# A change to a kernel

A Trainium2 kernel in raw Bass. Each change is traced through the code before it is run; then its result is given, and at the end why.

## The inputs

From the reference program:

~~~python
D_MODEL = 1024
BATCH = 1
SEQ = 512
DEPTH = 2
CHUNK = 64
Q_BLOCK = 128
EPS = 1e-6
SSD_HEAD_DIM = 64
SSD_WIDTH = D_MODEL // 2
SSD_HEADS = SSD_WIDTH // SSD_HEAD_DIM
SSD_GROUPS = 2
SSD_STATE = 64
CONV_WIDTH = 4
XBC_WIDTH = SSD_WIDTH + 2 * SSD_GROUPS * SSD_STATE
POOL_WINDOWS = (2, 4, 8, 16)
POOL_GROUPS = len(POOL_WINDOWS)
POOL_WIDTH = D_MODEL // 4
POOL_GROUP_DIM = POOL_WIDTH // POOL_GROUPS
SB_HEAD_DIM = 64
SB_WIDTH = D_MODEL // 4
SB_HEADS = SB_WIDTH // SB_HEAD_DIM
MIX_WIDTH = SSD_WIDTH + POOL_WIDTH + SB_WIDTH
IN_WIDTH = SSD_WIDTH + XBC_WIDTH + SSD_HEADS + POOL_WIDTH + 3 * SB_WIDTH
PEER_HEADS = 8
PEER_TOPK = 16
N_KEYS = 128
N_EXPERTS = N_KEYS * N_KEYS
PEER_QDIM = 256
PEER_HALF = PEER_QDIM // 2
PEER_BLOCK = 128
kernel_name = "hybrid_ssd_pool_stickbreak_peer"
_drawn_inputs = setup_inputs
def setup_inputs(seed: int = 0):
    key = jax.random.key(seed)
    ks = jax.random.split(key, 22)
    L, D = DEPTH, D_MODEL
    f32 = jnp.float32
    nrm = jax.random.normal
    dt0 = jnp.exp(jax.random.uniform(ks[9], (L, SSD_HEADS), f32,
                                     float(np.log(1e-3)), float(np.log(1e-1))))
    return {
        'x': nrm(ks[0], (BATCH, SEQ, D), f32),
        'c': nrm(ks[1], (BATCH, D), f32),
        'ada_w': nrm(ks[2], (L, D, 6 * D), f32) * (0.5 * D ** -0.5),
        'ada_b': nrm(ks[3], (L, 6 * D), f32) * 0.01,
        'mix_norm_g': 1.0 + 0.05 * nrm(ks[4], (L, D), f32),
        'ffn_norm_g': 1.0 + 0.05 * nrm(ks[5], (L, D), f32),
        'w_in': nrm(ks[6], (L, D, IN_WIDTH), f32) * D ** -0.5,
        'conv_w': nrm(ks[7], (L, CONV_WIDTH, XBC_WIDTH), f32) * CONV_WIDTH ** -0.5,
        'conv_b': nrm(ks[8], (L, XBC_WIDTH), f32) * 0.01,
        'dt_bias': dt0 + jnp.log(-jnp.expm1(-dt0)),
        'a_log': jnp.log(jax.random.uniform(ks[10], (L, SSD_HEADS), f32, 1.0, 16.0)),
        'd_skip': 1.0 + 0.05 * nrm(ks[11], (L, SSD_HEADS), f32),
        'ssd_norm_g': 1.0 + 0.05 * nrm(ks[12], (L, SSD_WIDTH), f32),
        'pool_w': nrm(ks[13], (L, POOL_GROUPS, POOL_GROUP_DIM, POOL_GROUP_DIM), f32) * POOL_GROUP_DIM ** -0.5,
        'pool_scale': 1.0 + 0.1 * nrm(ks[14], (L, POOL_WIDTH), f32),
        'w_out': nrm(ks[15], (L, MIX_WIDTH, D), f32) * MIX_WIDTH ** -0.5,
        'peer_wq': nrm(ks[16], (L, D, PEER_HEADS * PEER_QDIM), f32) * D ** -0.5,
        'peer_keys': nrm(ks[17], (L, PEER_HEADS, 2, N_KEYS, PEER_HALF), f32) * PEER_HALF ** -0.5,
        'peer_u': nrm(ks[18], (L, N_EXPERTS, D), f32) * D ** -0.5,
        'peer_v': nrm(ks[19], (L, N_EXPERTS, D), f32),
        'final_norm_g': 1.0 + 0.05 * nrm(ks[20], (D,), f32),
    }
def setup_inputs(seed=0):
    import zlib
    import numpy as np
    out = dict(_drawn_inputs(seed))
    spreads = {}
    factors = {'conv_b': 3.489}
    for name, (base, spread) in spreads.items():
        noise = np.random.default_rng([zlib.crc32(name.encode()), seed]).standard_normal(out[name].shape)
        drawn = base * np.exp(spread * noise) if base else spread * noise
        out[name] = jnp.asarray(drawn.astype(out[name].dtype))
    for name, factor in factors.items():
        out[name] = (out[name] * factor).astype(out[name].dtype)
    return out
~~~

## The kernel

This version passes the check below. Parts that the changes do not touch are left out, as marked.

~~~python
from contextlib import ExitStack
import concourse.bass as bass
from concourse import mybir
F32 = mybir.dt.float32
F32R = mybir.dt.float32r
F16 = mybir.dt.float16
BF16 = mybir.dt.bfloat16
U32 = mybir.dt.uint32
ALU = mybir.AluOpType
ACT = mybir.ActivationFunctionType
AX = mybir.AxisListType
P = 128
# ... lines 13 to 15 left out
T = 512
NT = T // P
EPS = 1e-6
HEADS = 8
HD = 64
SB_HEADS = 4
XS0, B0, C0, XP0, Z0, Q0, K0, V0 = 0, 4, 5, 6, 8, 12, 13, 14
PAIR = 4
# ... lines 24 to 27 left out
N_Q = 16
N_KEYS = 128
OUT0 = N_IN
WQ0 = OUT0 + N_OUT
U0 = WQ0 + N_Q
EV0 = U0 + N_KEYS
# ... lines 34 to 40 left out
ADA_GROUPS = ADA_COLS // T
# ... lines 42 to 44 left out
FIRST_ADA = (0, 2, 1, 4, 3, 6, 5, 7)
assert sorted(FIRST_ADA) == list(range(KT))
SEGS = 16
PH = 8
TOPK = 16
HK = PH * TOPK
# ... lines 51 to 55 left out
EXTRA = 32
SLOTS = P // EXTRA
TG = P + EXTRA
TD = T - TG
RAWS = 3
GROUP = 4
GROUPS = N_KEYS // GROUP
GKEPT = 2
GWIDE = 64
GSTORED = 4
GCHUNK = (TD - GKEPT * GWIDE) // GSTORED
GSPILL = GSTORED * GCHUNK
QUAD = 4
QUADS = TD // QUAD
CHUNK_FIRST = [c * GCHUNK // QUAD for c in range(GSTORED)] + [(GSPILL + c * GWIDE) // QUAD for c in range(GKEPT + 1)]
assert GCHUNK % QUAD == 0 and GSPILL + GKEPT * GWIDE == TD and CHUNK_FIRST[-1] == QUADS
def chunk_of(q):
    c = max(c for c in range(GSTORED + GKEPT) if CHUNK_FIRST[c] <= q)
    return c, q - CHUNK_FIRST[c]
# ... lines 75 to 89 stand in the diff
def quads_of(n):
# ... lines 91 to 100 stand in the diff
    return [(c, part) for c in range(GSTORED) for part in range(STORES)
            if CHUNK_FIRST[c + 1] - 1 in quads_of(n - part)]
assert sum(len(stores_of(n)) for n in range(N_KEYS)) == GSTORED * STORES
HELD = GROUP
# ... lines 105 to 108 left out
UG = HK + EXTRA
GATHERS = 2 * UG
EARLY_GATHERS = (0, 6, 7, 7)
EARLY = sum(EARLY_GATHERS)
AHEAD = 30
AHEAD_SLOTS = 12
AHEAD_FROM = 4
AHEAD_SET = 4
POOL_GATHER_AT = [11, 12, 13, 14, 15, 16, 17, 18, 19, 20, 21, 22, 23, 24, 25, 26, 27, 28, 29, 30, 31, 33, 34, 35, 37, 38]
U_GATHERS = [0] * N_KEYS
# ... lines 119 to 129 stand in the diff
PARAMS = [("ada_b", 48), ("g_mix", KT), ("g_ffn", KT), ("conv_w", 24), ("conv_b", 6), ("ssd_g", 4),
          ("pool_scale", 2), ("d_skip", 4), ("dt_bias", HEADS), ("a_log", HEADS),
          ("w_dt", KT * HEADS), ("pool_w", 2 * P)]
PCOL = {}
_c = 0
for _n, _w in PARAMS:
    PCOL[_n] = (_c, _w)
# ... lines 137 to 142 left out
assert [c for n in range(N_Q - 1) for c in chunks_of(n)] == list(range(GAP_ADA, ADA_CHUNKS))
# ... lines 144 to 151 left out
class Steps:
    def __init__(self, eng, sem, settled=None):
        self.eng, self.sem, self.settled, self.n = eng, sem, settled, 0
    def settle(self):
        self.eng.sem_inc(self.settled, 1)
    def mark(self, ins):
        ins.then_inc(self.sem, 1)
        self.n += 1
        return self.n
    def link(self, ins):
        ins.then_inc(self.sem, 1)
        self.n += 1
        self.eng.wait_ge(self.sem, self.n)
def build(nc, xT, cT, final_g, adaw, wst, params, keysT, u_0, u_1, v_0, v_1, g_dram, a_dram, outT):
    u_rows, v_rows = (u_0, u_1), (v_0, v_1)
    ctx = ExitStack()
    with ctx:
        def sb(name, shape, dt=F32, where=ctx):
            return where.enter_context(nc.sbuf_tensor(name, shape, dt))
        def sem(name):
            return ctx.enter_context(nc.semaphore(name))
# ... lines 173 to 177 left out
        iota = sb("iota", [P, P])
# ... lines 179 to 278 left out
        arg.append(raw_rows[:, 0:WA])
        zs += [raw_rows[:, WA:2 * WA], raw_rows[:, 2 * WA:3 * WA]]
        nlk.append(pj[:, Z0:Z0 + 4, :].rearrange("p a t -> p (a t)")[:, 0:WA])
# ... lines 282 to 287 left out
            return tile.rearrange("p (a b) -> p a b", b=2 * P)[:, 0:5:2, 0:P], tile[:, O4[3]:O4[3] + P]
        router = ExitStack()
        sb("r_pad", [P, N_IN * PJW], where=router)
        sb("r_h32", [P, KT * T], where=router)
# ... lines 292 to 298 stand in the diff
        topi = sb("topi", [P, NT, SEGS, TOPK], where=router)
        act_out = sb("act_out", [P, 2, 2, TD], where=router)
        ring = sb("ring", [P, RING, D], where=router)
        coef = sb("coef", [P, 2, TD], where=router)
        sb("r_coef", [P, D - 2 * TD], where=router)
        gidx = sb("gidx", [P, UG], U32, where=router)
        ggate = sb("ggate", [P, UG], where=router)
        gact = sb("gact", [P, UG], where=router)
        gcoef = sb("gcoef", [P, UG], where=router)
        router.close()
        r2 = ExitStack()
        i16 = sb("i16", [P, 2, NT, TOPK], U32, where=r2)
# ... lines 311 to 315 left out
        bestp = sb("bestp", [P, PH, TOPK], U32, where=r2)
        posu = sb("posu", [P, 2, HK], U32, where=r2)
        pick = sb("pick", [P, HK, TOPK], where=r2)
        route = sb("route", [P, 3, HK], where=r2)
# ... lines 320 to 343 stand in the diff
            return stages[:, c % 2, :, :].rearrange("p e t -> p (e t)")[:, 0:N_KEYS * GCHUNK].rearrange("p (e t) -> p e t", e=N_KEYS)
        ex = ExitStack()
        gates = [sb(f"gates{s}", [P, GSTORED, GROUP, GCHUNK], where=ex) for s in range(2)]
        sb("ex_to_gates", [P, 18432 - 2 * GSTORED * GROUP * GCHUNK], where=ex)
        act_in = [sb(f"act_in{s}", [P, 2, 2, TD], where=ex) for s in range(2)]
        c_hi_first = sb("c_hi_first", [P, 2, TD], F32R, where=ex)
        c_lo_first = sb("c_lo_first", [P, 1, TD], F32R, where=ex)
# ... lines 351 to 367 left out
        bank = [banks[:, i, :] for i in range(8)]
# ... lines 369 to 461 left out
        s_scv = sem("key_scores_taken")
        s_shift = sem("gate_exponent_ready")
        s_gexp = sem("gate_exp_ready")
# ... lines 465 to 471 stand in the diff
        s_gidx = sem("gather_rows_known")
        s_xtr = sem("extra_rows_spread")
        s_gidx2 = sem("extra_gather_rows_known")
# ... lines 475 to 509 left out
        def _(sp):
            sp.dma_start(cond[:, :], cT).then_inc(s_cin, 16)
            for h in range(2):
                half = slice(h * KT // 2, (h + 1) * KT // 2)
                sp.dma_start(x[:, half, :], xT[:, half, :]).then_inc(s_in[h], 16)
# ... lines 515 to 520 left out
            def store_act(l, p):
                sp.wait_ge(s_taken, l * TAKEN + p * 2 + (U0 + 4))
                sp.dma_start(a_dram[p // 2, :, p % 2, :, :], act_out[:, p % 2, :, :]).then_inc(s_ast[p % 2], 16)
            def load_acts(l, g):
                s = g % 2
                if g >= 3:
                    sp.wait_ge(s_cp, l * N_KEYS + (g - 1) * GROUP)
# ... lines 528 to 530 left out
            def load_gates(l, g):
                s = g % 2
                rows = row_of(g * GROUP)
                if g >= 2:
                    sp.wait_ge(s_cp, l * N_KEYS + (g - 1) * GROUP)
                sp.dma_start(gates[s][:, :, :, :],
                             g_dram[:, :, rows:rows + GROUP, :].rearrange("c p b t -> p c b t")
                             ).then_inc(s_gin[s], 16)
# ... lines 539 to 545 left out
            for l in range(LAYERS):
                for n in range(0 if l > 0 else RAWS, STREAM):
                    if l + 1 < LAYERS and n == U0 + 4:
                        sp.wait_ge(s_rhs, (l + 1) * RHS_PARTS)
                        sp.dma_start(par[:, :], params[l + 1]).then_inc(s_par, 16)
# ... lines 551 to 564 stand in the diff
                    if EV0 + 6 <= n < STREAM - 2 and (n - EV0 + 2) % GROUP == 0:
                        if n > EV0 + 6:
                            load_acts(l, (n - EV0 + 2) // GROUP)
                        load_gates(l, (n - EV0 + 2) // GROUP)
                    load_w(l, n)
                    if U0 + 6 <= n < EV0 + 6 - HELD and n % 2 == 0:
                        store_act(l, (n - U0 - 6) // 2)
# ... lines 572 to 576 left out
        def _(pool):
# ... lines 578 to 610 left out
            def lo(l, n):
# ... lines 612 to 614 left out
                pool.tensor_tensor(w_lo[g % 2][:, :, :].rearrange("p a b -> p (a b)"), w_raw[:, g % RAWS, :],
                                   w_hi[g % 2][:, :, :].rearrange("p a b -> p (a b)").bitcast(F32),
                                   ALU.subtract).then_inc(s_wl, 1)
# ... lines 618 to 647 left out
        def _(act):
            steps = Steps(act, s_act)
            def hi(l, n):
# ... lines 651 to 656 left out
                nc.scalar.activation(w_hi[g % 2][:, :, :].rearrange("p a b -> p (a b)"), w_raw[:, g % RAWS, :],
                                     ACT.Copy).then_inc(s_wh, 1)
            def norm_square(k):
                nc.scalar.activation(h32[:, k, :], x[:, k, :], ACT.Square).then_inc(s_sq, 1)
            def seed_root(psum, c, eps, sem_out):
                steps.link(nc.scalar.activation(nrm[:, 0, c], psum, ACT.Ln, bias=eps))
                nc.scalar.activation(nrm[:, 2, c], nrm[:, 0, c], ACT.Exp, scale=-0.5).then_inc(sem_out, 1)
# ... lines 664 to 673 left out
            def ada_rows(at, i):
# ... lines 675 to 678 left out
                nc.scalar.activation(row_place(n), bank[ADA_BANK[at][i]][:, :], ACT.Copy).then_inc(s_arow, 1)
            act.wait_ge(s_cin, 16)
            nc.scalar.activation(tiny[:, 0, 0:KT], cond[:, :], ACT.Silu).then_inc(s_cond, 1)
            for l in range(LAYERS):
# ... lines 683 to 706 left out
                def att_exps(h):
# ... lines 708 to 713 left out
                    nc.scalar.activation(ez[h % 2][:, :], ez[h % 2][:, :], ACT.Exp, scale=-1.0).then_inc(s_ez, 1)
# ... lines 715 to 717 left out
                def keep_high(h):
                    act.wait_ge(s_nlk, l * 4 + h + 1)
                    nc.scalar.activation(nlk_hi[h][:, :], nlk[h % 2][:, :], ACT.Copy).then_inc(s_nh, 1)
                def tile_copy(n):
                    scale = HD ** -0.5 if n in (Q0, Q0 + PAIR) else 1.0
                    nc.scalar.activation(pj[:, n, PAD:PJW], bank[n % 2][:, :], ACT.Copy, scale=scale).then_inc(s_taken, 1)
                for n in range(N_IN - 1):
# ... lines 725 to 735 left out
                    if n == 2:
                        act.wait_ge(s_dtg, l + 1)
                        nc.scalar.activation(dt_part, bank[4][:, :], ACT.Copy).then_inc(s_dtp, 1)
# ... lines 739 to 765 left out
                nc.scalar.activation(hH[:, 4:6, :], mixed[:, 4:6, :], ACT.Copy).then_inc(s_hh, 1)
                act.wait_ge(s_vt, l + 1)
                for j in range(2):
                    ins = nc.scalar.activation(v_tok[:, :, j * P:(j + 1) * P],
                                               bank[5 + j][:, :].rearrange("p (t c) -> p t c", t=NT), ACT.Copy)
                ins.then_inc(s_vtv, 1)
# ... lines 772 to 774 left out
                for g in range(2):
                    act.wait_ge(s_ymix, l * 2 + g + 1)
                    nc.scalar.activation(hH[:, 2 * g:2 * g + 2, :], mixed[:, 2 * g:2 * g + 2, :], ACT.Copy).then_inc(s_hh, 1)
# ... lines 778 to 789 left out
                nc.scalar.activation(hH[:, 6, :], mixed[:, 6, :], ACT.Copy).then_inc(s_hh, 1)
# ... lines 791 to 796 left out
                nc.scalar.activation(hH[:, 7, :], mixed[:, 7, :], ACT.Copy).then_inc(s_hh, 1)
# ... lines 798 to 800 left out
                for k in range(KT - 1):
                    act.wait_ge(s_taken, l * TAKEN + OUT0 + k + 3)
                    norm_square(k)
                    if k == 3:
                        hi(l, WQ0)
# ... lines 806 to 808 left out
                hi(l, WQ0 + 1)
                normed_hi(l, 1)
                for n in range(N_Q):
                    s = n % 2
                    hi(l, WQ0 + n + 2)
                    act.wait_ge(s_sc, l * N_Q + n + 1)
                    nc.scalar.activation(qT[:, s, :], bank[s][:, :], ACT.Copy).then_inc(s_taken, 1)
                    if n == N_Q - 1:
                        nc.scalar.preload_act_table_set("gelu_and_others")
                    if l == 0 and n in (5, 9):
                        ada_rows(1, (n - 5) // 4)
# ... lines 820 to 825 stand in the diff
                        act.wait_ge(s_ast[p % 2], (l * (GROUPS - 1) + p // 2) * 16)
                    nc.scalar.activation(act_out[:, p % 2, n % 2, :], bank[n % 2][:, 0:TD], ACT.Gelu).then_inc(s_taken, 1)
                    if n == ROW_STOP[3] + 1:
                        act.wait_ge(s_htr2, l + 1)
                        for h in range(2):
                            nc.scalar.activation(htok2[:, h * T:(h + 1) * T], bank[3 + h][:, :], ACT.Copy).then_inc(s_htv, 1)
                    if n in EXP_AT:
                        act.wait_ge(s_shift, l * NT + EXP_AT.index(n) + 1)
                        nc.scalar.activation(bestv[:, :, :], bestv[:, :, :], ACT.Exp).then_inc(s_gexp, 1)
                    for tt in range(2, NT + 1):
                        if n != ROW_STOP[tt] + 1:
# ... lines 837 to 845 stand in the diff
                            act.wait_ge(s_gst[c % 2], (l * (GSTORED // 2) + c // 2) * STORES * 16)
# ... lines 847 to 854 stand in the diff
                        act.wait_ge(s_gv, l * QUADS + CHUNK_FIRST[c + 1] + 2)
                        act.dma_start(g_dram[c][:, e, :].rearrange("p e t -> p (e t)"),
                                      gate_home(c)[:, e, :].rearrange("p e t -> p (e t)")).then_inc(s_gst[c % 2], 16)
                    if n >= N_KEYS - 2:
                        b = n - (N_KEYS - 2)
                        act.wait_ge(s_cp, l * N_KEYS + b + 1)
                        nc.scalar.activation(c_hi[b], coef[:, b, :], ACT.Copy).then_inc(s_chi, 1)
                act.wait_ge(s_gd, l * GATHERS + UG)
                nc.scalar.activation(gcoef[:, :], gact[:, :], ACT.Gelu).then_inc(s_ga, 1)
                for b in range(N_KEYS):
                    if b + 2 < N_KEYS:
                        act.wait_ge(s_cp, l * N_KEYS + b + 3)
                        nc.scalar.activation(c_hi[(b + 2) % GROUP], coef[:, b % 2, :], ACT.Copy).then_inc(s_chi, 1)
                    if b < N_KEYS - 1:
                        hi(l, EV0 + b + 2)
# ... lines 870 to 875 left out
        def _(pe):
            mm = nc.tensor.matmul
# ... lines 878 to 928 left out
            for l in range(LAYERS):
                def ada_chunk(at, c):
# ... lines 931 to 934 left out
                    first, final = 0, KT - 1
                    if n < KT:
                        first, final = FIRST_ADA[0], FIRST_ADA[-1]
# ... lines 938 to 943 left out
                def modulation(at, i, b):
# ... lines 945 to 947 left out
                    for m in range(T // P):
                        ins = mm(out[:, m, :], row_place(n)[:, m * P:(m + 1) * P], ident[:, 0:P:P // ADA_GROUPS], start=True, stop=True)
                    ins.then_inc(s_adam, 1)
# ... lines 951 to 991 left out
                def decay_sums():
                    pe.wait_ge(s_dta, l + 1)
                    mm(bank[5][:, 64:96], tri_le[:, :], tiny[:, 7, :], start=True, stop=True)
                    mm(bank[5][:, 96:128], ones[:, :], tiny[:, 7, :], start=True, stop=True).then_inc(s_acs, 1)
# ... lines 996 to 1128 left out
                def att_sums(h, rows=range(NT)):
# ... lines 1130 to 1134 left out
                    for i in rows:
                        b, o = ATT_BANK[h % 2][i]
                        for j in range(i, NT):
                            sign = neg_ge[:, :] if j == i else neg_ge[:, 0:1].broadcast_to([P, P])
                            out, part = bank[b][:, o + (j - i) * P:o + W4[i]], slice(O4[j], O4[j] + W4[j])
# ... lines 1140 to 1293 left out
                for tt in range(2, NT + 1):
# ... lines 1295 to 1299 left out
                        extra_rhs()
                    route_rows(tt - 1)
                    with pe.Fori(ROW_STOP[tt] // 2 + 1, ROW_STOP[tt + 1] // 2 if tt < NT else GATE0 // 2) as i:
                        for j in range(2):
# ... lines 1304 to 1315 stand in the diff
                    for j in range(tiles):
# ... lines 1317 to 1331 stand in the diff
                    for j in range(2):
                        u_tile(i * 2 + j, j)
                def v_block(b, j, first=False, final=False):
                    pe.wait_ge(s_wh, l * STREAM + b + (EV0 + 1))
                    pe.wait_ge(s_wl, l * STREAM + b + (EV0 + 1))
                    pe.wait_ge(s_coef, l * N_KEYS + b + 1)
                    for k in (2, 3, 4, 5, 6, 7, 0, 1) if first else range(KT):
                        if first and k < 2:
                            pe.wait_ge(s_taken, l * TAKEN + TAKEN + 1 + k)
                        for w, c in ((w_hi, c_hi), (w_hi, c_lo), (w_lo, c_hi)):
                            last = mm(bank[k][:, TG:T], w[j % 2][:, k, :], c[j],
                                      start=(first and w is w_hi and c is c_hi), stop=(final and w is w_lo))
# ... lines 1344 to 1351 left out
                pe.wait_ge(s_gv, l * QUADS + QUADS + 2)
# ... lines 1353 to 1364 left out
        def _(dve):
# ... lines 1366 to 1368 left out
            def lo(l, n):
# ... lines 1370 to 1375 left out
                v.tensor_tensor(w_lo[g % 2][:, :, :].rearrange("p a b -> p (a b)"), w_raw[:, g % RAWS, :],
                                w_hi[g % 2][:, :, :].rearrange("p a b -> p (a b)").bitcast(F32),
                                ALU.subtract).then_inc(s_wl, 1)
# ... lines 1379 to 1382 left out
            def normed(m):
                dve.wait_ge(s_root, m + 1)
                inv_root(bank[3][:, 0:P], D, slice(0, P)).then_inc(s_nroot, 1)
            def modulated(l, which):
# ... lines 1387 to 1394 left out
                for k in range(KT):
                    dve.wait_ge(s_hh, l * HI_PARTS + (which * (KT + 5) + k + 1))
                    v.scalar_tensor_tensor(hL[:, k, :], h32[:, k, :], mod[:, 3 * which, k:k + 1],
                                           hH[:, k, :].bitcast(F32), ALU.add, ALU.subtract).then_inc(s_rhs, 1)
# ... lines 1399 to 1401 left out
            for j, p0, w in ((0, 0, 2), (0, 64, 4), (1, 0, 8), (1, 64, 16)):
                ins = v.tensor_scalar(inv_count[p0:p0 + 64, j, :], inv_count[p0:p0 + 64, j, :], float(w), None, ALU.min)
            ins.then_inc(s_const, 1)
# ... lines 1405 to 1411 left out
            part = [tiny[:, 1 + i, 0:TOPK] for i in range(3)]
# ... lines 1413 to 1430 left out
            for l in range(LAYERS):
# ... lines 1432 to 1442 left out
                for k in range(KT):
                    ins = v.tensor_scalar(h32[:, k, :], h32[:, k, :], mod[:, 0, k:k + 1], None, ALU.add)
                ins.then_inc(s_h32, 1)
# ... lines 1446 to 1484 left out
                def decay_diffs():
# ... lines 1486 to 1488 left out
                    v.tensor_tensor(q(10), bank[5][:, 96:128], q(8), ALU.subtract).then_inc(s_acv, 1)
# ... lines 1490 to 1496 left out
                def cb_masked():
                    for g in range(2):
                        dve.wait_ge(s_cb, l * 2 + g + 1)
                        v.tensor_tensor(cbm[:, g, :, :], bank[5 - 2 * g][:, :].rearrange("p (t c) -> p t c", t=NT),
                                        tri_le[:, :].unsqueeze(1).broadcast_to([P, NT, P]), ALU.mult).then_inc(s_cbv, 1)
# ... lines 1502 to 1518 left out
                def scan_matrix(tt):
# ... lines 1520 to 1523 left out
                    for g in range(2):
                        dve.wait_ge(s_exp, l * 8 + tt * 2 + g + 1)
                        v.tensor_tensor(smat[:, g, :].rearrange("p (h c) -> p h c", h=4),
                                        seg[:, g, :].rearrange("p (h c) -> p h c", h=4),
                                        cbm[:, g, tt, :].unsqueeze(1).broadcast_to([P, 4, P]), ALU.mult).then_inc(s_sm, 1)
                def scan_taken(tt):
                    dve.wait_ge(s_y, l * NT + tt + 1)
                    if tt < NT - 1:
                        for g in range(2):
# ... lines 1533 to 1535 left out
                            if tt == 0:
                                ins = v.tensor_copy(st, gain)
                            else:
                                total = tiny[r, 13, tt * HEADS + 4 * g:tt * HEADS + 4 * g + 4].unsqueeze(2).broadcast_to([64, 4, HD])
                                link(v.tensor_tensor(st, st, total, ALU.mult))
                                ins = v.tensor_tensor(st, st, gain, ALU.add)
                            if g == 1:
                                ins.then_inc(s_st, 1)
                    if tt == 0:
                        v.tensor_copy(y_tok[:, tt, :], bank[3][:, :]).then_inc(s_yv, 1)
                    else:
                        for g in range(2):
                            c = slice(g * 256, (g + 1) * 256)
                            ins = v.tensor_tensor(heads(y_tok[:, tt, c]), heads(bank[4 + g][:, c]),
# ... lines 1550 to 1552 left out
                def zs_from(h, places, rows):
                    for i in rows:
                        b, o = places[i]
                        ins = v.tensor_copy(zs[h][:, O4[i]:O4[i] + W4[i]], bank[b][:, o:o + W4[i]])
# ... lines 1557 to 1561 left out
                for n in range(N_IN):
# ... lines 1563 to 1582 left out
                    if n == 13:
                        dve.wait_ge(s_pm, l + 1)
                        for j in range(2):
                            ins = v.tensor_scalar(mixed[:, 4 + j, :], bank[2 + 4 * j][:, :], pcol("pool_scale")[:, j:j + 1], None, ALU.mult)
                        ins.then_inc(s_pmv, 1)
# ... lines 1588 to 1611 left out
                    if n == 11:
                        link(v.tensor_tensor(pool_a[:, 1, 15:], pool_c[:, 1, 15:], pool_c[:, 1, 7:PJW - 8], ALU.add))
                        for p0, j, src in ((0, 1, pool_c), (64, 1, pool_a)):
                            ins = averaged(p0, j, src)
                        link(ins)
                        v.tensor_tensor(pooled[:, :, :], pooled[:, :, :], xp[:, :, PAD:], ALU.subtract).then_inc(s_pool, 1)
# ... lines 1618 to 1637 left out
                def keep_low(h):
                    dve.wait_ge(s_nh, l * 2 + h - 1)
                    v.tensor_tensor(nlk_lo[h][:, :], nlk[h % 2][:, :], nlk_hi[h][:, :].bitcast(F32), ALU.subtract).then_inc(s_nl, 1)
# ... lines 1641 to 1655 left out
                def y_root():
                    dve.wait_ge(s_yroot, l + 1)
                    inv_root(bank[1][:, 0:2 * P], 2 * P, slice(P, 3 * P)).then_inc(s_ynroot, 1)
                def y_normed(g):
                    dve.wait_ge(s_yrows, l * 2 + g + 1)
                    for j in (2 * g, 2 * g + 1):
                        ins = v.scalar_tensor_tensor(mixed[:, j, :], xbc[:, j, :], ssd_g[:, j:j + 1],
                                                     bank[g][:, :], ALU.mult, ALU.mult)
                    ins.then_inc(s_ymix, 1)
                def mixed_low(part, a, b):
                    dve.wait_ge(s_hh, l * HI_PARTS + (KT + part))
# ... lines 1667 to 1746 left out
                v.tensor_copy(htok2[:, :].rearrange("p (k s j) -> p k s j", k=KT, s=SLOTS),
                              h32[:, :, P:TG].unsqueeze(2).broadcast_to([P, KT, SLOTS, EXTRA])).then_inc(s_hsh, 1)
# ... lines 1749 to 1756 left out
                for n in range(N_Q + 1):
                    first = second = 0
                    if n < N_Q - 1:
                        lo(l, WQ0 + n + 3)
                    if n < N_Q:
                        dve.wait_ge(s_sc, l * N_Q + n + 3)
                        steps.settle()
                        first = mark(each(lambda tt: v.max(topv[:, tt, n, 0:8], scored(n, tt))))
                    if n >= 2:
                        dve.wait_ge(s_dve, listed)
                        first = mark(index_rows(n - 2))
# ... lines 1768 to 1771 left out
                    if n < N_Q:
                        dve.wait_ge(s_dve, first)
# ... lines 1774 to 1790 left out
                def gather_v(k):
                    n = l * GATHERS + UG + k
                    dve.wait_ge(*gather_sem(l, UG + k))
                    row = gather_slot(l, UG + k)
                    acc = vacc if k < HK else vacc2
                    if k in (0, HK):
                        ins = v.tensor_scalar(acc[:, :], row, gcoef[:, k:k + 1], None, ALU.mult)
                    else:
                        dve.wait_ge(s_gd, n)
                        ins = v.scalar_tensor_tensor(acc[:, :], row, gcoef[:, k:k + 1], acc[:, :],
                                                     ALU.mult, ALU.add)
                    ins.then_inc(s_gd, 1)
                def one_hots(q):
# ... lines 1804 to 1825 stand in the diff
                top_at = bank[5][:, HK:HK + PH]
                step_at = bank[5][:, 2 * HK:3 * HK].rearrange("p (h k) -> p h k", h=PH)
                row_at = bank[5][:, 3 * HK:4 * HK].rearrange("p (h k) -> p h k", h=PH)
                full = [P, PH, TOPK, TOPK]
# ... lines 1830 to 1832 left out
                def first_rows(tt):
# ... lines 1834 to 1836 left out
                    link(v.tensor_tensor(step_at[:, :, 1:TOPK], ti[:, :, 0, 1:TOPK], row_at[:, :, 0:TOPK - 1], ALU.subtract))
                    v.tensor_copy(row_at, ti[:, :, 1, :])
                def candidates(tt):
# ... lines 1840 to 1842 left out
                    for a, b, w in PAIR_BOXES:
                        box = [P, PH, b - a, w]
                        ins = v.tensor_tensor(cand[:, :, o:o + (b - a) * w].rearrange("p h (a b) -> p h a b", b=w),
# ... lines 1846 to 1855 left out
                def shifted():
                    link(v.tensor_copy(top_at, bestv[:, :, 0]))
                    v.tensor_tensor(bestv[:, :, :], bestv[:, :, :], top_at.unsqueeze(2).broadcast_to([P, PH, TOPK]),
                                    ALU.subtract).then_inc(s_shift, 1)
# ... lines 1860 to 1873 left out
                def picked(tt, a):
                    at, of, op, rows = ((first_at, pair_start[:, :], ALU.is_ge, step_at),
# ... lines 1876 to 1878 left out
                    for ranks, w in boxes:
                        box = [P, PH, 8, w]
                        ins = v.tensor_tensor(pk4[:, :, ranks, 0:w], by_rank(at)[:, :, ranks].unsqueeze(3).broadcast_to(box),
                                              of[:, 0:w].unsqueeze(1).unsqueeze(1).broadcast_to(box), op)
                    link(ins)
                    for ranks, w in boxes:
                        ins = v.tensor_tensor(pk4[:, :, ranks, 0:w], pk4[:, :, ranks, 0:w],
# ... lines 1886 to 1889 left out
                    for ranks, w in boxes:
                        ins = v.reduce_sum(by_rank(route[:, a, :])[:, :, ranks], pk4[:, :, ranks, 0:w], AX.X)
                    link(ins)
                def gated(tt):
# ... lines 1894 to 1896 left out
                    gate = ggate[:, 0:HK] if tt == 0 else route[:, 2, :]
                    ins = v.tensor_tensor(gate.rearrange("p (h k) -> p h k", h=PH), bestv[:, :, :],
# ... lines 1899 to 1903 left out
                    else:
                        ins.then_inc(s_rt, 1)
# ... lines 1906 to 1941 left out
                def coefs(b):
# ... lines 1943 to 1947 left out
                    if g == 0:
                        dve.wait_ge(s_taken, l * TAKEN + U0 + 2 + e + 1)
# ... lines 1950 to 1954 left out
                    v.tensor_tensor(coef[:, b % 2, 0:GSPILL].rearrange("p (c t) -> p c t", c=GSTORED),
                                    act[:, 0:GSPILL].rearrange("p (c t) -> p c t", c=GSTORED),
                                    gates[s][:, :, j, :], ALU.mult)
                    v.tensor_tensor(coef[:, b % 2, GSPILL:TD].rearrange("p (c t) -> p c t", c=GKEPT),
                                    act[:, GSPILL:TD].rearrange("p (c t) -> p c t", c=GKEPT),
                                    stages[:, :, e, :], ALU.mult).then_inc(s_cp, 1)
                def coef_low(b):
                    dve.wait_ge(s_chi, l * N_KEYS + b + 1)
                    v.tensor_tensor(c_lo[b % GROUP], coef[:, b % 2, :], c_hi[b % GROUP].bitcast(F32),
                                    ALU.subtract).then_inc(s_coef, 1)
                k = EARLY
                assert gathered == EARLY
# ... lines 1967 to 1984 stand in the diff
                        coefs(n - (N_KEYS - 2))
                    lo(l, U0 + n + 2)
                    if n >= N_KEYS - 2:
                        coef_low(n - (N_KEYS - 2))
                assert k == UG
# ... lines 1990 to 2082 left out
~~~

## The check

Each version is built for the chip and then run in the instruction-level simulator with its race detector on. The run must end, and the outputs must be finite and agree with the reference within bounds. A version can fail by a data race, a semaphore race, a deadlock, NaN or inf, wrong values, a read of memory that it has not written, or a refusal by the build. The simulator fills memory that was never written with NaN and refuses most reads of bytes that still belong to an earlier tile.

## Change 1, to the kernel above

~~~diff
--- before.py
+++ after.py
@@ -75,15 +75,18 @@
 ROW_STOP = {2: 20, 3: 28, 4: 38}
 EXP_AT = (6, 13, 21, 30)
 GATE0 = 42
-GATE1 = 102
-GATE_LOOP = 8
-OH_SLOTS = 4
+GATE1 = N_KEYS - 8
+GATE_LOOP = 16
+GATE_LOOPS = 4
+DOUBLE = [*range(7, 72, 8), 75]
+OH_SLOTS = 3
 EXPONENT = 0x7F800000
 MANTISSA = 0x007FFFFF
 GATE_UP = 12
 GATE_ONE = (127 + GATE_UP) << 23
 PARTS_AT = 2 * P - EXTRA
-PARTS1 = GATE0 + 8
+PARTS0 = 28
+assert PARTS_AT - PARTS0 * 4 <= P
 POOL_LO0 = U0 + 2
 GATHER0 = 37
 POOL_LO1 = U0 + GATHER0 + 2
@@ -91,10 +94,9 @@
     if not GATE0 <= n < GATE1:
         return []
     i = n - GATE0
-    first = i // 2 * 3 + i % 2
-    return [q for q in ([first] if i % 2 == 0 else [first, first + 1]) if q < QUADS]
+    first = i + len([d for d in DOUBLE if d < i])
+    return [first, first + 1] if i in DOUBLE else [first]
 assert [q for n in range(N_KEYS) for q in quads_of(n)] == list(range(QUADS))
-assert quads_of(PARTS1 + 1)[-1] * QUAD < PARTS_AT
 STORES = 4
 STORE_KEYS = N_KEYS // STORES
 def stores_of(n):
@@ -119,11 +121,10 @@
 for _n in range(GATHER0, GATE0):
     U_GATHERS[_n] = 2
 assert EARLY + sum(U_GATHERS) == AHEAD and len(POOL_GATHER_AT) <= AHEAD and POOL_GATHER_AT[-1] < GATHER0 + 2
-for _n in range(GATE0, GATE1):
-    U_GATHERS[_n] = 2 if len(quads_of(_n + 1)) < 2 and (_n - GATE0) // 2 % 5 not in (1, 3) else 1
-for _n in range(GATE1, N_KEYS - 1):
-    U_GATHERS[_n] = 2
-U_GATHERS[GATE1 + 1] = 3
+for _n in range(GATE0, N_KEYS - 1):
+    U_GATHERS[_n] = 1 if len(quads_of(_n + 1)) > 1 or _n == N_KEYS - 2 or _n % 2 and _n % 3 and _n + 1 < GATE1 else 2
+for _n in range(N_KEYS - 4, GATE0, -9):
+    U_GATHERS[_n] -= sum(U_GATHERS) > UG - EARLY and U_GATHERS[_n] > 1
 assert sum(U_GATHERS) + EARLY == UG and U_GATHERS[N_KEYS - 1] == 0, (UG - EARLY, sum(U_GATHERS))
 V_GATHERS = [0] + [2 if _b % 4 == 3 or _b in (33, 65, 97) else 1 for _b in range(1, N_KEYS - 1)] + [0]
 assert sum(V_GATHERS) == UG, sum(V_GATHERS)
@@ -292,7 +293,8 @@
         sb("r_nrm", [P, 4 * T], where=router)
         keys = sb("keys", [P, SEGS, N_KEYS], where=router)
         qT = sb("qT", [P, 2, T], where=router)
-        idxT = sb("idxT", [P, 3, TD], where=router)
+        route_at = sb("route_at", [P, QUADS, 2, QUAD, 2], F16, where=router)
+        gate_pow = sb("gate_pow", [P, TD], where=router)
         spread = sb("spread", [P, P], where=router)
         sb("r_idx", [P, 3 * TG - P], where=router)
         topv = sb("topv", [P, NT, SEGS, TOPK], where=router)
@@ -320,24 +322,24 @@
         gsum = sb("gsum", [P, 2, PH], where=r2)
         r2.close()
         r3 = ExitStack()
-        onea = [sb(f"onea{s}", [P, QUAD, 2, P], F16, where=r3) for s in range(2)]
-        oneb = [sb(f"oneb{s}", [P, QUAD, P], BF16, where=r3) for s in range(2)]
-        sb("r3_low", [P, 2048 - 1536], where=r3)
+        sb("r3_gates", [P, GSTORED * GROUP * GCHUNK], where=r3)
+        oneh = [sb("oneh0", [P, 4, QUAD, P], F16, where=r3)]
+        sb("r3_low", [P, 2048 - 1024 - GSTORED * GROUP * GCHUNK], where=r3)
         stages = sb("stages", [P, 2, N_KEYS, GWIDE], where=r3)
         iota16 = sb("iota16", [P, P], F16, where=r3)
-        gate16 = sb("gate16", [P, 2 * 112], F16, where=r3)
-        sb("r3_idx", [P, 19904 - 18432 - 64 - 112], where=r3)
-        gate_hi = sb("gate_hi", [P, TD], where=r3)
-        onea += [sb(f"onea{s}", [P, QUAD, 2, P], F16, where=r3) for s in range(2, OH_SLOTS)]
-        oneb += [sb(f"oneb{s}", [P, QUAD, P], BF16, where=r3) for s in range(2, OH_SLOTS)]
-        gate_lo = sb("gate_lo", [P, TD], where=r3)
+        gate_parts = [sb("gate_parts0", [P, PARTS0, 2, QUAD, 2], F16, where=r3)]
+        sb("r3_route", [P, 19776 - 18432 - 64 - PARTS0 * 8], where=r3)
+        oneh += [sb(f"oneh{s}", [P, 4, QUAD, P], F16, where=r3) for s in range(1, OH_SLOTS)]
+        gate_parts.append(sb("gate_parts1", [P, QUADS - PARTS0, 2, QUAD, 2], F16, where=r3))
         r3.close()
-        gate_pow = idxT[:, 2, :]
+        mantissa = stages[:, 0, 0:4, :].rearrange("p e t -> p (e t)")[:, 0:TD - PARTS_AT]
         def gather_slot(l, k):
             if k < AHEAD:
                 i = AHEAD_FROM + k % AHEAD_SLOTS
                 return stages[:, i // 8, :, :].rearrange("p e t -> p (e t)")[:, i % 8 * D:(i % 8 + 1) * D]
             return ring[:, (l * (GATHERS - AHEAD) + k - AHEAD) % RING, :]
+        def by_expert(l, q):
+            return bank[2 + q % 2][:, :].rearrange("p (t e) -> p e t" if l == 0 else "p (e t) -> p e t", t=QUAD)
         def gate_home(c):
             if c >= GSTORED:
                 return stages[:, c % 2, :, :]
@@ -465,7 +467,9 @@
         s_rt = sem("route_ready")
         s_rtt = sem("route_transposed")
         s_idx = sem("route_rows_ready")
-        s_oh = sem("one_hots_ready")
+        s_eq = sem("one_hots_ready")
+        s_bp = sem("gate_powers_in")
+        s_oh = sem("gate_parts_in")
         s_hsh = sem("gather_rhs_shifted")
         s_htr = sem("gather_rhs_transposed")
         s_htv = sem("gather_rhs_ready")
@@ -551,14 +555,14 @@
                     if n == OUT0 + 5:
                         sp.wait_ge(s_ymix, l * 2 + 2)
                         sp.dma_start(keys[:, :, :], keysT[l]).then_inc(s_keys, 16)
-                    if n == U0 + GATE1 + 8:
+                    if n == EV0 - 12:
                         for s in range(2):
                             sp.wait_ge(s_gst[s], (l + 1) * (GSTORED // 2) * STORES * 16)
+                        load_gates(l, 0)
+                    if n == EV0 - 4:
                         sp.wait_ge(s_gv, (l + 1) * QUADS + 2)
                         load_acts(l, 1)
-                    if n == U0 + GATE1 + 10:
-                        load_gates(l, 0)
-                    if n == U0 + GATE1 + 14:
+                    if n == EV0 - 2:
                         load_gates(l, 1)
                     if n == EV0 + 2:
                         load_acts(l, 2)
@@ -820,6 +824,13 @@
                 if l == 0:
                     ada_rows(1, 2)
                 for n in range(N_KEYS):
+                    for q in quads_of(n):
+                        act.wait_ge(s_eq, l * QUADS + q + 1)
+                        for t in range(QUAD):
+                            at = q * QUAD + t
+                            oh = oneh[q % OH_SLOTS][:, 1, t, :]
+                            ins = nc.scalar.activation(oh.bitcast(BF16), oh, ACT.Copy, scale=gate_pow[:, at:at + 1])
+                        ins.then_inc(s_bp, 1)
                     hi(l, U0 + n + 2)
                     p = n // 2
                     if n % 2 == 0 and l * GROUPS + p // 2 > 0:
@@ -837,9 +848,13 @@
                             continue
                         act.wait_ge(s_rtt, l * (NT - 1) + tt - 1)
                         t0 = EXTRA if tt == 2 else 0
-                        nc.scalar.activation(idxT[:, :, (tt - 2) * P - EXTRA + t0:(tt - 1) * P - EXTRA],
-                                             bank[2][:, 0:3 * P].rearrange("p (a b) -> p a b", a=3)[:, :, t0:P],
-                                             ACT.Copy).then_inc(s_idx, 1)
+                        t1 = (tt - 1) * P - EXTRA
+                        c = slice(t1 - P + t0, t1)
+                        for a in range(2):
+                            of = bank[2][:, a * P + t0:(a + 1) * P].rearrange("p (q t) -> p q t", t=QUAD)
+                            nc.scalar.activation(route_at[:, c.start // QUAD:c.stop // QUAD, a, :, :],
+                                                 of.unsqueeze(3).broadcast_to([P, (P - t0) // QUAD, QUAD, 2]), ACT.Copy)
+                        nc.scalar.activation(gate_pow[:, c], bank[2][:, 2 * P + t0:3 * P], ACT.Copy).then_inc(s_idx, 1)
                     for q in quads_of(n):
                         c, i = chunk_of(q)
                         if i == 0 and c >= 2:
@@ -847,8 +862,7 @@
                         home = gate_home(c)
                         act.wait_ge(s_gm, l * QUADS + q + 1)
                         nc.scalar.activation(
-                            home[:, :, i * QUAD:(i + 1) * QUAD].rearrange("p e t -> p t e"),
-                            bank[2 + q % 2][:, :].rearrange("p (t e) -> p t e", t=QUAD),
+                            home[:, :, i * QUAD:(i + 1) * QUAD], by_expert(l, q),
                             ACT.Copy, scale=2.0 ** -GATE_UP).then_inc(s_gv, 1)
                     for c, part in stores_of(n):
                         e = slice(part * STORE_KEYS, (part + 1) * STORE_KEYS)
@@ -1304,12 +1318,12 @@
                             u_tile(i * 2 + j, j)
                 pe.wait_ge(s_idx, l * (NT - 1) + NT - 1)
                 steps.settle()
-                per = GATE_LOOP // 2 * 3
+                per = GATE_LOOP // 8 * 9
                 def gate_quad(u):
+                    oh = oneh[u % OH_SLOTS]
                     for t in range(QUAD):
-                        out = bank[2 + u % 2][:, t * P:(t + 1) * P]
                         for part in range(2):
-                            last = mm(out, onea[u % OH_SLOTS][:, t, part, :], oneb[u % OH_SLOTS][:, t, :],
+                            last = mm(by_expert(l, u)[:, :, t], oh[:, 2 + part, t, :], oh[:, 1, t, :].bitcast(BF16),
                                       start=(part == 0), stop=(part == 1))
                     last.then_inc(s_gm, 1)
                 def gate_tiles(i, tiles):
@@ -1317,15 +1331,17 @@
                         u_tile(i * GATE_LOOP + (GATE0 + j), j % 2)
                         for u in quads_of(GATE0 + j):
                             pe.wait_ge(s_oh, l * QUADS + u + 1 + i * per)
+                            pe.wait_ge(s_bp, l * QUADS + u + 1 + i * per)
                             pe.wait_ge(s_gv, l * QUADS + u + 1 + i * per)
                             gate_quad(u)
-                loops = (GATE1 - GATE0) // GATE_LOOP
+                loops = GATE_LOOPS
                 with pe.Fori(0, loops) as i:
                     gate_tiles(i, GATE_LOOP)
                 for n in range(GATE0 + loops * GATE_LOOP, GATE1):
                     u_tile(n, n % 2)
                     for u in quads_of(n):
                         pe.wait_ge(s_oh, l * QUADS + u + 1)
+                        pe.wait_ge(s_bp, l * QUADS + u + 1)
                         pe.wait_ge(s_gv, l * QUADS + u + 1)
                         gate_quad(u)
                 with pe.Fori(GATE1 // 2, N_KEYS // 2) as i:
@@ -1804,22 +1820,30 @@
                     n = l * QUADS + q
                     if n >= OH_SLOTS:
                         dve.wait_ge(s_gm, n - OH_SLOTS + 1)
-                    for t in range(QUAD):
-                        at = slice(q * QUAD + t, q * QUAD + t + 1)
-                        for part, gate in enumerate((gate_hi, gate_lo)):
-                            v.tensor_scalar(onea[q % OH_SLOTS][:, t, part, :], iota16[:, :], idxT[:, 0, at], gate[:, at],
-                                            ALU.is_equal, ALU.mult)
-                        ins = v.tensor_scalar(oneb[q % OH_SLOTS][:, t, :], iota16[:, :], idxT[:, 1, at], gate_pow[:, at],
-                                              ALU.is_equal, ALU.mult)
-                    ins.then_inc(s_oh, 1)
-                def gate_parts(c):
-                    half = gate16[:, 0:c.stop - c.start]
-                    link(v.tensor_scalar(gate_lo[:, c].bitcast(U32), gate_pow[:, c].bitcast(U32), MANTISSA, GATE_ONE,
+                    full = [P, 2 * QUAD, P // 2, 2]
+                    v.tensor_tensor(oneh[q % OH_SLOTS][:, 0:2, :, :].rearrange("p a t (e two) -> p (a t) e two", two=2),
+                                    iota16[:, :].rearrange("p (e two) -> p e two", two=2).unsqueeze(1).broadcast_to(full),
+                                    route_at[:, q, :, :, :].rearrange("p a t two -> p (a t) two").unsqueeze(2).broadcast_to(full),
+                                    ALU.is_equal).then_inc(s_eq, 1)
+                def scaled_one_hots(q):
+                    dve.wait_ge(s_eq, l * QUADS + q + 1)
+                    oh = oneh[q % OH_SLOTS]
+                    full = [P, 2, QUAD, P // 2, 2]
+                    v.tensor_tensor(oh[:, 2:4, :, :].rearrange("p a t (e two) -> p a t e two", two=2),
+                                    oh[:, 0, :, :].rearrange("p t (e two) -> p t e two", two=2).unsqueeze(1).broadcast_to(full),
+                                    gate_parts[q >= PARTS0][:, q - PARTS0 * (q >= PARTS0), :, :, :].unsqueeze(3).broadcast_to(full),
+                                    ALU.mult).then_inc(s_oh, 1)
+                def parts_of(c):
+                    a = c.start // QUAD >= PARTS0
+                    q = slice(c.start // QUAD - PARTS0 * a, c.stop // QUAD - PARTS0 * a)
+                    hi, lo = gate_parts[a][:, q, 0, :, :], gate_parts[a][:, q, 1, :, :]
+                    of = mantissa[:, 0:c.stop - c.start]
+                    pairs = of.rearrange("p (q t) -> p q t", t=QUAD).unsqueeze(3).broadcast_to([P, q.stop - q.start, QUAD, 2])
+                    link(v.tensor_scalar(of.bitcast(U32), gate_pow[:, c].bitcast(U32), MANTISSA, GATE_ONE,
                                          ALU.bitwise_and, ALU.bitwise_or))
-                    link(v.tensor_copy(half, gate_lo[:, c]))
+                    link(v.tensor_copy(hi, pairs))
                     v.tensor_scalar(gate_pow[:, c].bitcast(U32), gate_pow[:, c].bitcast(U32), EXPONENT, None, ALU.bitwise_and)
-                    v.tensor_copy(gate_hi[:, c], half)
-                    link(v.tensor_tensor(gate_lo[:, c], gate_lo[:, c], half, ALU.subtract))
+                    link(v.tensor_tensor(lo, pairs, hi, ALU.subtract))
                 first_at = bank[5][:, 0:HK]
                 second_at = first_at.rearrange("p (h k) -> p h k", h=PH)
                 col_at = bank[5][:, HK:2 * HK]
@@ -1967,18 +1991,21 @@
                 dve.wait_ge(s_htv, 2 * l + 2)
                 dve.wait_ge(s_wl, l * STREAM + POOL_LO1)
                 for n in range(GATHER0, N_KEYS):
+                    if n == GATHER0:
+                        v.tensor_copy(iota16[:, :], iota[:, :])
+                        dve.wait_ge(s_idx, l * (NT - 1) + NT - 2)
+                        parts_of(slice(0, PARTS0 * QUAD))
+                        parts_of(slice(PARTS0 * QUAD, PARTS_AT))
+                    if n == GATE0 - 1:
+                        dve.wait_ge(s_idx, l * (NT - 1) + NT - 1)
+                        parts_of(slice(PARTS_AT, TD))
+                    for q in quads_of(n + 1):
+                        one_hots(q)
                     for _ in range(U_GATHERS[n]):
                         gather_u(k)
                         k += 1
-                    if n == GATHER0:
-                        v.tensor_copy(iota16[:, :], iota[:, :])
-                        dve.wait_ge(s_idx, l * (NT - 1) + NT - 2)
-                        gate_parts(slice(0, PARTS_AT))
-                    if n == PARTS1:
-                        dve.wait_ge(s_idx, l * (NT - 1) + NT - 1)
-                        gate_parts(slice(PARTS_AT, TD))
                     for q in quads_of(n + 1):
-                        one_hots(q)
+                        scaled_one_hots(q)
                     if n == N_KEYS - 2:
                         dve.wait_ge(s_gv, (l + 1) * QUADS + 2)
                     if n >= N_KEYS - 2:
~~~

### Trace

1. Hunks in order.
- Constants: GATE1=120, GATE_LOOP=16, four loops, DOUBLE, OH_SLOTS=3, PARTS0=28.
- `quads_of` and `U_GATHERS` are rewritten.
- SBUF: idxT becomes `route_at` and `gate_pow`; onea/oneb become `oneh`; gate_hi/gate_lo/gate16 become `gate_parts` plus `mantissa`, which lies in `stages`; `by_expert` is a view of banks 2 and 3.
- Semaphores `s_eq` and `s_bp` are new.
- SP: `load_gates(l, 0)` moves before `load_acts(l, 1)`.
- ACT: scales `oh[1]` in place, fills `route_at`, evacuates through `by_expert`.
- PE: new operands and a wait on `s_bp`.
- DVE: one comparison and one product per quad; `parts_of` moves.

2. Counts. TD=352, QUADS=88, GCHUNK=56, CHUNK_FIRST=0,14,28,42,56,72,88. `range(7, 72, 8)` has 9 entries, so DOUBLE has 10. Tiles 42..119 are 78, and 78+10=88. The last, i=77, gives [87]. Sixteen tiles hold 18 quads, and per=16//8*9=18. 18%3=0 and 18%2=0, so slot and bank in the PE loop are right on every trip. The first 64 tiles hold 72 quads, and the remainder starts at n=106 with quad 72. The counts agree.

3. `U_GATHERS` assertion. Tiles 37..41 give 10. Of the 85 entries 42..126, ones are: ten before doubles (48,56,...,112,116, all even), 25 odd non-multiples of 3 from 43 to 117 (38 less 13), and 126. That is 36 ones and 49 twos, 134, so the sum is 144 against 140. The loop visits 124 (to 143), 115 (already 1), 106 (142), 97, 88, 79 (all 1), 70 (141), 61, 52 (140). 20+140=160=UG, so this build check holds.

4. SBUF layout, in words. r3: r3_gates 896, oneh0 896..1920, pad 128, stages 2048..18432, iota16 to 18496, gate_parts0 224 to 18720, pad 1056 to 19776, oneh1 to 20800, oneh2 to 21824, gate_parts1 480 to 22304. The pad of 1056 equals route_at (704) plus gate_pow (352), the old idxT. A consistent router placement is idxT at 18720, spread at 19776, topv at 20256, topi at 21280, act_out at 22304; r_pad's width is unseen, but the paddings fit this. The new buffers end at act_out.

5. Does oneh1 destroy `spread`, which used to survive? Its first write is quad 1, at DVE n=42, after the wait on `s_idx` NT-1 at n=41. That needs PE's last `route_rows`, issued after `extra_rows()` in the same PE program, and MATMULs complete in program order.

6. Does `mantissa`, 2048..2176, hit routing scratch at n=37, when PE may not yet have transposed the last rows of `route`? In r2, i16 (128), bestp (128) and posu (256) precede pick (2048), so route starts no lower than 2560 whatever the hidden lines add. No overlap with route. The ahead gathers use stage 0 from slot 4, word 6144 up. Chunk 0 is written over `mantissa` by ACT only after `s_gm` of quad 0, which needs `s_oh`, issued after the third `parts_of`. The overwrite by chunk 0 is closed by `parts_of(slice(PARTS_AT, TD))` standing before `one_hots`.

7. `parts_of`. Slices 0:112, 112:224, 224:352 give widths 112, 112, 128, within 128. Quads 0..27 land in gate_parts0; 28..55 and 56..87 land in gate_parts1 at 0..27 and 28..59, filling its 60. The masking of `gate_pow` follows the linked read, and the final link stands after it. hi is at most 8192 in F16; the residual is rounded to F16, as onea's low part was. Values keep their precision.

8. `route_at`. tt=2: t0=32, c=0:96, 24 quads; tt=3: 96:224; tt=4: 224:352. The input is [P,24,4,2] for the first, matching the output. Indices up to 127 are exact in F16. `s_idx` is raised by the last of three ACT instructions, on a strict FIFO.

9. One-hots. `one_hots` compares [P,8,64,2]. Slot 0 is the row one-hot; slot 1 is scaled by ACT in place into BF16, two bytes over two. DVE meanwhile reads slot 0 and writes slots 2 and 3, disjoint from slot 1. PE waits for `s_oh` and `s_bp`, then reads slots 2, 3 and 1. Reuse: `dve.wait_ge(s_gm, n - OH_SLOTS + 1)`; quad 3 waits for 1, freeing slot 0. At the layer turn 88%3=1, so q=0 of layer 1 waits for 86 while quad 87 used slot 0. Does that leave a race? No: DVE waited for `s_gv` at (l+1)*88+2 at n=126, after quad 87's matmuls.

10. Operand legality. `full = [P, 2, QUAD, P // 2, 2]` has four free dims, where other DVE operands show at most three. The Trainium skill's scalar-operand page describes the tensor_tensor layout as three 3-D patterns. Joining contiguous dims leaves out [1,1024], in0 [0,2][1,512], and in1 [2,8][0,64][1,2]: each fits three. Whether the builder joins them is not shown, so this stays a residual risk.

11. PE output. Layer 0 writes contiguous 128-column blocks; layer 1 writes columns with step 4. Each t opens with start and closes before the next t. The Trainium skill's PSUM page says `first_mm` clears bits, not data, so the finished t values stay. ACT's view uses the same `by_expert`, so the layout matches. `s_gv` starts 2 high, so `u + 1` means quad u-2 is out of that bank.

12. Deadlock with three slots. At double tile m with quads q and q+1, DVE n=m-1 waits for q-2, in tile m-2. That tile needs weights m-2, ready from DVE n=m-4 and ACT m-4. ACT at m waits for `s_eq` before `hi(m+2)`, but tile m's weights are already out. Quad q+3, prepared at n=m+1, waits for q in tile m, which needs `s_oh` and `s_bp` already due. No cycle is visible. At n=37 the `s_idx` wait needs ACT tile 29. At n=41 it needs PE through tile 39, whose `lo` came from n=37.

13. SP. At EV0-12 it waits for all gate stores; quad 55 is in tile 91, with parts at 91..94, ahead of U0+116. gates0 is 0..896, which r3 leaves unused. gates1 (896..1792, over oneh0) and act_in1 (19840..21248, over oneh1 and oneh2) follow `sp.wait_ge(s_gv, (l + 1) * QUADS + 2)` at U0+124; quad 87 is in tile 119. Ordered.

14. Weighing. No certain fault emerged. The riskiest new access is `mantissa` written into `stages` at n=37, closed by the order in step 6. What remains is the four-free-dim operand and unseen layout lines. The forecast is that the version passes.

Verdict before the run: it passes the check (chance of passing: 70 in 100).

### Result

The version passed the check. It also gave the right result on a Trainium2 chip.

## Why change 1 passed

A near version failed with a data race:

~~~text
RaceCondition: Single-core race (core 0)
WRITE(act_in0) without proper synchronization with prior op READ(gate_pow) which is Activation instruction #888, but this WRITE is only synchronized with Activation instructions through #885. The current op is SDMA packets on HWDGE queue of SP (qSPDynamicHW) engines 0,1,2,3,4,5,6,7,8,9,10,11,12,13,14,15 (#245 on engine 0).
Prior Instruction I-6948 : ACT Activation wait:S[one_hots_ready]>=88 out=[dt.bfloat16@oneh0_set+512:[[2048, 128], [1, 128]]] in=[dt.float16@oneh0_set+512:[[2048, 128], [1, 128]], 0, dt.float32@gate_pow_set+348:[[352, 128], [1, 1]], 0] func=ActivationFunctionType.Copy 
[cut]
~~~

From that version to this one (the hunks that bear on the fault; 6 others are left out):

~~~diff
--- before.py
+++ after.py
@@ -76,7 +76,8 @@
 EXP_AT = (6, 13, 21, 30)
 GATE0 = 42
-GATE1 = N_KEYS - 2
-GATE_LOOP = 6
-GATE_LOOPS = 13
+GATE1 = N_KEYS - 8
+GATE_LOOP = 16
+GATE_LOOPS = 4
+DOUBLE = [*range(7, 72, 8), 75]
 OH_SLOTS = 3
 EXPONENT = 0x7F800000
@@ -554,12 +556,12 @@
                         sp.wait_ge(s_ymix, l * 2 + 2)
                         sp.dma_start(keys[:, :, :], keysT[l]).then_inc(s_keys, 16)
-                    if n == U0 + GATE1 + 8:
+                    if n == EV0 - 12:
                         for s in range(2):
                             sp.wait_ge(s_gst[s], (l + 1) * (GSTORED // 2) * STORES * 16)
+                        load_gates(l, 0)
+                    if n == EV0 - 4:
                         sp.wait_ge(s_gv, (l + 1) * QUADS + 2)
                         load_acts(l, 1)
-                    if n == U0 + GATE1 + 10:
-                        load_gates(l, 0)
-                    if n == U0 + GATE1 + 14:
+                    if n == EV0 - 2:
                         load_gates(l, 1)
                     if n == EV0 + 2:
~~~

The easiest place to break is the refill of `act_in0`. By the printed sizes `act_in0` covers words 18432..19840 and `gate_pow` likely 19424..19776, so a load into `act_in0` overwrites gate powers that ACT reads for quad 87.

SP's stream order protects it. At `n == EV0 - 4` SP executes `sp.wait_ge(s_gv, (l + 1) * QUADS + 2)`, before `load_acts(l, 2)` at `n == EV0 + 2`. `s_gv` for quad 87 needs its matmuls, which wait on `s_bp`, raised by the last scaled copy. The read is therefore over.

The near version put that wait at `n == U0 + GATE1 + 8` with `GATE1 = N_KEYS - 2`, which is U0+134, or EV0+6. SP reached `load_acts(l, 2)` four steps earlier, and for g=2 the printed `s_cp` wait does not apply. The message shows this: the write of `act_in0` is ordered through Activation #885, while #888 reads `gate_pow_set+348`, the first token of quad 87. It does not name the load, and the DMA line is left out, but group 2 is the only `load_acts` call that the near version's SP issues in a layer before that wait.

The deciding rule is from the code: a wait protects only what SP issues after it. The original kernel, with GATE1=102, waited at U0+110. Pinning it to EV0 restores the order, and the version also ran correctly on the chip.

The trace in hindsight. The forecast was right. Step 13 decided it: it tied the late loads to the `s_gv` wait at U0+124, with quad 87 in tile 119. It applied this to gates1 and act_in1 only. The overlap of act_in0 with `gate_pow` was not named, although steps 4 and 13 give the addresses for it, and step 14 ranked `mantissa` as riskiest instead. The result settles step 10's doubt: the product with four free dims builds and gives right values (the comparison has only three). Step 4's router placement and step 6's offsets rested on partly left-out declarations.

To carry over. When a wait in a streaming loop is placed by a constant that the change moves, recompute its trip number and check that it still precedes every later load into memory it guards, including loads placed by another constant.
